# A change to a kernel

A Trainium2 kernel in Tile for eight cores. Each change is traced through the code before it is run; then its result is given, and at the end why.

## The inputs

From the reference program:

~~~python
D_MODEL = 1024
BATCH = 1
SEQ = 256
DEPTH = 2
N_A_LAYERS = DEPTH // 2
N_B_LAYERS = DEPTH - N_A_LAYERS
A_CHUNK = 128
A_GROUPS = 8
A_WIDTH = 2 * D_MODEL
A_GROUP_DIM = A_WIDTH // A_GROUPS
B_HEADS = 16
B_HEAD_DIM = D_MODEL // B_HEADS
B_BLOCK = 256
B_TOPK = 3
B_QCHUNK = 32
N_EXPERTS = 64
TOP_K = 8
N_GROUPS = 8
TOPK_GROUPS = 4
EXPERT_DIM = 256
SHARED_DIM = 256
ROUTED_SCALE = 2.5
MOE_ROW_BLOCK = 128
RMS_EPS = 1e-6
LN_EPS = 1e-5
NEG_INF = -1e30
kernel_name = 'hybrid_gmlp_moba_moe_yoco'
_drawn_inputs = setup_float32
def setup_float32(seed: int = 0) -> dict:
    key = jax.random.key(0)
    ks = jax.random.split(key, 32)
    f32 = jnp.float32
    def nrm(k, shape, s):
        return jax.random.normal(k, shape, f32) * s
    D = D_MODEL
    return {
        'x': nrm(ks[0], (BATCH, SEQ, D), 1.0),
        'c': nrm(ks[1], (BATCH, D), 1.0),
        'ada_w': nrm(ks[2], (DEPTH, D, 6 * D), 0.2 * D ** -0.5),
        'ada_b': nrm(ks[3], (DEPTH, 6 * D), 0.02),
        'norm_mix': 1.0 + nrm(ks[4], (DEPTH, D), 0.02),
        'norm_ffn': 1.0 + nrm(ks[5], (DEPTH, D), 0.02),
        'a_w_in': nrm(ks[6], (N_A_LAYERS, D, 2 * A_WIDTH), D ** -0.5),
        'a_b_in': nrm(ks[7], (N_A_LAYERS, 2 * A_WIDTH), 0.02),
        'a_ln_g': 1.0 + nrm(ks[8], (N_A_LAYERS, A_WIDTH), 0.02),
        'a_ln_b': nrm(ks[9], (N_A_LAYERS, A_WIDTH), 0.02),
        'a_w_s': nrm(ks[10], (N_A_LAYERS, A_GROUPS, A_CHUNK, A_CHUNK), 0.5 * A_CHUNK ** -0.5),
        'a_b_s': 1.0 + nrm(ks[11], (N_A_LAYERS, A_GROUPS, A_CHUNK), 0.02),
        'a_w_out': nrm(ks[12], (N_A_LAYERS, A_WIDTH, D), A_WIDTH ** -0.5),
        'kv_norm': 1.0 + nrm(ks[13], (D,), 0.02),
        'kv_ada_w': nrm(ks[14], (D, 2 * D), 0.2 * D ** -0.5),
        'kv_ada_b': nrm(ks[15], (2 * D,), 0.02),
        'kv_w_k': nrm(ks[16], (D, D), D ** -0.5),
        'kv_w_v': nrm(ks[17], (D, D), D ** -0.5),
        'b_w_q': nrm(ks[18], (N_B_LAYERS, D, D), D ** -0.5),
        'b_w_o': nrm(ks[19], (N_B_LAYERS, D, D), D ** -0.5),
        'moe_router': nrm(ks[20], (DEPTH, D, N_EXPERTS), D ** -0.5),
        'moe_bias': nrm(ks[21], (DEPTH, N_EXPERTS), 0.01),
        'moe_w_gate': nrm(ks[22], (DEPTH, N_EXPERTS, D, EXPERT_DIM), D ** -0.5),
        'moe_w_up': nrm(ks[23], (DEPTH, N_EXPERTS, D, EXPERT_DIM), D ** -0.5),
        'moe_w_down': nrm(ks[24], (DEPTH, N_EXPERTS, EXPERT_DIM, D), EXPERT_DIM ** -0.5),
        'sh_w_gate': nrm(ks[25], (DEPTH, D, SHARED_DIM), D ** -0.5),
        'sh_w_up': nrm(ks[26], (DEPTH, D, SHARED_DIM), D ** -0.5),
        'sh_w_down': nrm(ks[27], (DEPTH, SHARED_DIM, D), SHARED_DIM ** -0.5),
        'final_norm': 1.0 + nrm(ks[28], (D,), 0.02),
    }
def setup_float32(seed=0):
    import zlib
    import numpy as np
    out = dict(_drawn_inputs(seed))
    spreads = {}
    factors = {'norm_mix': 8.0,
     'norm_ffn': 3.374,
     'a_b_in': 8.0,
     'a_ln_g': 8.0,
     'a_ln_b': 8.0,
     'a_b_s': 8.0,
     'kv_norm': 8.0,
     'kv_ada_w': 3.145,
     'kv_ada_b': 8.0,
     'final_norm': 2.739}
    for name, (base, spread) in spreads.items():
        noise = np.random.default_rng([zlib.crc32(name.encode()), seed]).standard_normal(out[name].shape)
        drawn = base * np.exp(spread * noise) if base else spread * noise
        out[name] = __import__('jax').numpy.asarray(drawn.astype(out[name].dtype))
    for name, factor in factors.items():
        out[name] = (out[name] * factor).astype(out[name].dtype)
    return out
def setup_inputs():
    return {k: jnp.asarray(v).astype(jnp.bfloat16) for k, v in setup_float32(0).items()}
~~~

## The kernel

This version passes the check below. Lines that stand in the diff are not repeated here, as marked.

~~~python
from contextlib import ExitStack
from concourse import mybir, bass
BF = mybir.dt.bfloat16
F16 = mybir.dt.float16
F32 = mybir.dt.float32
AF = mybir.ActivationFunctionType
ALU = mybir.AluOpType
# ... lines 8 to 14 stand in the diff
        "ada_w": (None, W, None),
        "kv_ada_w": (W, None),
        "a_ln_g": (None, W),
        "a_ln_b": (None, W),
        "a_w_s": (None, W, None, None),
        "a_b_s": (None, W, None),
        "a_w_out": (None, W, None),
        "kv_w_k": (None, W),
        "kv_w_v": (None, W),
        "b_w_q": (None, None, W),
        "b_w_o": (None, W, None),
        "moe_w_gate": (None, W, None, None),
        "moe_w_up": (None, W, None, None),
        "moe_w_down": (None, W, None, None),
        "sh_w_gate": (None, None, W),
        "sh_w_up": (None, None, W),
        "sh_w_down": (None, W, None),
    }
def kernel(tc, ins, outs):
    nc = tc.nc
    es = ExitStack()
    with es:
        cst = es.enter_context(tc.tile_pool(name="cst", bufs=1))
        exp = es.enter_context(tc.tile_pool(name="exp", bufs=NEXP))
        wk = es.enter_context(tc.tile_pool(name="wk", bufs=2))
        ps = es.enter_context(tc.tile_pool(name="ps", bufs=4, space=bass.MemoryType.PSUM))
        pacc = es.enter_context(tc.tile_pool(name="pacc", bufs=1, space=bass.MemoryType.PSUM))
        def T(shape, dt, name):
            return cst.tile(shape, dt, name=name)
        adaA_d = T([128, 8, 16], F32, "adaA_d")
# ... lines 45 to 59 stand in the diff
            inc = cc.remote_dma_broadcast_einops(dst[:], src, remote_sem=s, repeat="R p f -> S p R f")
            cc.wait_inc(s, inc, acquire=[dst[:]])
        def agk(dst, src):
            s = next(semi)
            inc = cc.remote_dma_broadcast_einops(dst[:].rearrange("p k (r t) -> p k r t", r=8), src, remote_sem=s, repeat="R p k f -> S p k R f")
            cc.wait_inc(s, inc, acquire=[dst[:]])
        def a2a(dst, src):
            s = next(semi)
            inc = cc.remote_dma_broadcast_einops(dst[:], src, remote_sem=s, rearrange="R p S f -> S p R f")
            cc.wait_inc(s, inc, acquire=[dst[:]])
        chain = []
# ... lines 71 to 136 stand in the diff
            u = t[:, 2048:4096].rearrange("p (k f) -> p k f", k=8)
            d = t[:, 4096:6144].rearrange("p (f n) -> p f n", f=2)
            bulk(g, ins["moe_w_gate"][l, e].rearrange("(k p) f -> p k f", p=128))
            bulk(u, ins["moe_w_up"][l, e].rearrange("(k p) f -> p k f", p=128))
            bulk(d, ins["moe_w_down"][l, e].rearrange("(f p) n -> p f n", p=128))
            return g, u, d
        ident = T([128, 128], F16, "ident")
        identb = T([128, 128], BF, "identb")
        onesb = T([128, 128], BF, "onesb")
        one_row = T([1, 128], BF, "one_row")
        epsc = T([128, 1], F32, "epsc")
        cmask = T([128, 128], BF, "cmask")
        sel = T([8, 8, 128], F16, "sel")
        nc.gpsimd.memset(ident[:], 0.0)
        nc.gpsimd.affine_select(out=ident[:], in_=ident[:], compare_op=ALU.not_equal, fill=1.0, base=0, pattern=[[-1, 128]], channel_multiplier=1)
        nc.vector.memset(onesb[:], 1.0)
        nc.vector.memset(one_row[:], 1.0)
        nc.vector.memset(epsc[:], 1e-6)
        mhalf = T([128, 1], F32, "mhalf")
        nc.vector.memset(mhalf[:], -0.5)
        nc.vector.tensor_copy(out=identb[:], in_=ident[:])
        nc.gpsimd.memset(cmask[:], 0.0)
        nc.gpsimd.affine_select(out=cmask[:], in_=cmask[:], compare_op=ALU.is_ge, fill=-1e30, base=0, pattern=[[-1, 128]], channel_multiplier=1)
        nc.gpsimd.memset(sel[:], 0.0)
        nc.gpsimd.affine_select(out=sel[:], in_=sel[:], compare_op=ALU.not_equal, fill=1.0, base=0, pattern=[[-1, 8], [0, 128]], channel_multiplier=1)
        def bank(name):
            return ps.tile([128, 512], F32, name=name, tag="bk")
        def bankh(name, dt=F16):
            return ps.tile([128, 1024], dt, name=name, tag="bk")
        p = bank("p_c")
        nc.tensor.matmul(out=p[:, 0:1], lhsT=crow[:], rhs=one_row[:, 0:1], start=True, stop=True)
        cth = T([128, 1], F32, "cth")
        ccol = T([128, 1], F32, "ccol")
        csil = T([128, 1], F16, "csil")
        nc.vector.tensor_copy(out=ccol[:], in_=p[:, 0:1])
        nc.scalar.activation(out=cth[:], in_=ccol[:], func=AF.Tanh, scale=0.5)
        nc.vector.tensor_scalar(out=cth[:], in0=cth[:], scalar1=0.5, scalar2=0.5, op0=ALU.mult, op1=ALU.add)
        nc.vector.tensor_mul(out=csil[:], in0=cth[:], in1=ccol[:])
        def ada_part(dst_sb, wtile, c0, n, o0=0):
# ... lines 176 to 185 stand in the diff
        vc = T([128, 166], F32, "vc")
        nc.vector.tensor_copy(out=vc[:], in_=p[:, 0:166])
        V2 = 128
        mod = T([128, 112], F32, "mod")
        def ada_sum(dst, c0, n, bias0):
            t = wk.tile([128, 64], F32, name=f"as{c0}", tag="adas")
            nc.vector.tensor_reduce(out=t[:, 0:n], in_=dst[:].rearrange("p r c -> p c r"), axis=AX.X, op=ALU.add)
            if isinstance(bias0, int):
                nc.vector.tensor_add(out=mod[:, c0 : c0 + n], in0=t[:, 0:n], in1=vc[:, bias0 : bias0 + n])
            else:
                for a, b0, m in bias0:
                    nc.vector.tensor_add(out=mod[:, c0 + a : c0 + a + m], in0=t[:, a : a + m], in1=vc[:, b0 : b0 + m])
# ... lines 198 to 209 stand in the diff
        h0 = early[0][:, 4096:6144].bitcast(F16).rearrange("p (t d) -> p t d", t=8)
        for half in range(2):
            p = bankh(f"p_x{half}")
            pv = p[:].rearrange("p (k t) -> p k t", k=4)
            for kk in range(4):
                k = half * 4 + kk
                for t in range(2):
                    nc.tensor.transpose(out=pv[:, kk, t * 128 : (t + 1) * 128], in_=xn[:, t, k * 128 : (k + 1) * 128], identity=ident[:])
            for kk in range(4):
                k = half * 4 + kk
                if kk % 2 == 0:
                    nc.vector.tensor_scalar(out=h0[:, k, :], in0=pv[:, kk, :], scalar1=Amix[:, k : k + 1], scalar2=mod[:, k : k + 1], op0=ALU.mult, op1=ALU.add)
                else:
                    nc.scalar.activation(out=h0[:, k, :], in_=pv[:, kk, :], func=AF.Identity, scale=Amix[:, k : k + 1], bias=mod[:, k : k + 1])
        xT = T([128, 8, 32], F32, "xT")
        p = bankh("p_xo", BF)
        for k in range(8):
            nc.tensor.transpose(out=p[:, k * 32 : (k + 1) * 32], in_=xo[:, k * 128 : (k + 1) * 128], identity=identb[0:32, 0:32])
        nc.vector.tensor_copy(out=xT[:].rearrange("p k t -> p (k t)"), in_=p[:, 0:256])
        wT = T([128, 128], BF, "wT")
        p = bankh("p_ws", BF)
        nc.tensor.transpose(out=p[:, 0:128], in_=wsr[:], identity=identb[:])
        nc.vector.tensor_copy(out=wT[:], in_=p[:, 0:128])
        nc.gpsimd.affine_select(out=wT[:], in_=wT[:], compare_op=ALU.is_ge, fill=0.0, base=0, pattern=[[1, 128]], channel_multiplier=-1)
        Cb = T([128, 2, 128], F32, "Cb")
        p = bank("p_cb")
        for d in range(2):
            nc.tensor.matmul(out=p[:, d * 128 : (d + 1) * 128], lhsT=Lb[:, d * 128 : (d + 1) * 128], rhs=wT[:], start=True, stop=False)
            nc.tensor.matmul(out=p[:, d * 128 : (d + 1) * 128], lhsT=one_row[:], rhs=bsrow[:], start=False, stop=True)
        nc.vector.tensor_copy(out=Cb[:].rearrange("p a b -> p (a b)"), in_=p[:, 0:256])
        v = T([128, 2, 256], F32, "v")
        bst = T([128, 2, 6], F32, "bst")
        for t in range(2):
            p = bank(f"p_gv{t}")
            for k in range(8):
# ... lines 245 to 252 stand in the diff
            for k in range(8):
                nc.tensor.matmul(out=p[:, 0:256], lhsT=winu[:, k, d * 128 : (d + 1) * 128], rhs=h0[:, k, :], start=(k == 0), stop=(k == 7))
            nc.scalar.activation(out=u[:, d, :], in_=p[:, 0:256], func=AF.Gelu_apprx_tanh, bias=vc[:, V2 + 36 + d : V2 + 37 + d])
        vn = T([128, 2, 256], F16, "vn")
        mv = T([128, 2, 2], F32, "mv")
        rs2 = T([128, 2], F32, "rs2")
        for t in range(2):
            bnc = wk.tile([128, 8, 6], F32, name=f"bnc{t}", tag="bnc")
            nc.vector.tensor_copy(out=bnc[:], in_=bn_d[:, :, t * 6 : (t + 1) * 6])
            nc.vector.bn_aggr(out=mv[:, t, :], in_=bnc[:])
            nc.vector.tensor_scalar(out=rs2[:, t : t + 1], in0=mv[:, t, 1:2], scalar1=1e-5, scalar2=None, op0=ALU.add)
            nc.gpsimd.tensor_tensor(out=rs2[:, t : t + 1], in0=rs2[:, t : t + 1], in1=mhalf[:], op=ALU.pow)
            nc.vector.tensor_scalar(out=vn[:, t, :], in0=v[:, t, :], scalar1=mv[:, t, 0:1], scalar2=rs2[:, t : t + 1], op0=ALU.subtract, op1=ALU.mult)
        y = T([128, 2, 256], F16, "y")
        for d in range(2):
            p = bank(f"p_sv{d}")
            for t in range(2):
                nc.tensor.matmul(out=p[:, t * 128 : (t + 1) * 128], lhsT=vn[:, t, d * 128 : (d + 1) * 128], rhs=wT[:], start=True, stop=True)
            tmp = wk.tile([128, 2, 128], F32, name=f"svt{d}", tag="svt")
            nc.vector.scalar_tensor_tensor(
                out=tmp[:], in0=p[:, 0:256].rearrange("p (a b) -> p a b", a=2), scalar=vc[:, V2 + 32 + d : V2 + 33 + d],
                in1=Cb[:, d : d + 1, :].broadcast_to([128, 2, 128]), op0=ALU.mult, op1=ALU.add)
            nc.vector.tensor_mul(out=y[:, d, :], in0=tmp[:].rearrange("p a b -> p (a b)"), in1=u[:, d, :])
        adaB_s = T([128, 32], F32, "adaB_s")
        ada_part(adaB_s, adw, 16, 32)
        ag(adaB_d, adaB_s[:])
# ... lines 279 to 294 stand in the diff
            for r in range(8):
                nc.tensor.matmul(out=p[:, 0:256], lhsT=ident[:], rhs=dst[:, r, :], start=(r == 0), stop=(r == 7))
            x2 = T([128, 8, 32], F32, f"xT{i}")
            nc.vector.tensor_add(out=x2[:].rearrange("p k t -> p (k t)"), in0=p[:, 0:256], in1=xT_cur[0][:].rearrange("p k t -> p (k t)"))
            xT_cur[0] = x2
        xT_cur = [xT]
        pacc_t = pacc.tile([128, 2048], F32, name="acc_g", tag="acc")
        for D in range(8):
            for d in range(2):
                nc.tensor.matmul(out=pacc_t[:, D * 256 : (D + 1) * 256], lhsT=wout[:, d, D * 128 : (D + 1) * 128], rhs=y[:, d, :], start=(d == 0 and D % 2 == 0), stop=(d == 1), skip_group_check=True)
        evac_gate(lambda D: pacc_t[:, D * 256 : (D + 1) * 256], 16, po[0])
        exchange(rs_d[0], 0, po[0])
        def rms_bc(i):
            x = xT_cur[0]
            sq = wk.tile([128, 8, 32], BF, name=f"sq{i}", tag="sq")
            nc.vector.tensor_mul(out=sq[:], in0=x[:], in1=x[:])
            p = bank(f"p_ss{i}")
            for k in range(8):
                nc.tensor.matmul(out=p[:, 0:32], lhsT=onesb[:], rhs=sq[:, k, :], start=(k == 0), stop=(k == 7))
            rs = wk.tile([128, 32], F32, name=f"rs{i}", tag="rsr")
            nc.scalar.activation(out=rs[:], in_=p[:, 0:32], func=AF.Ln, scale=1.0 / 1024, bias=epsc[:])
            nc.scalar.activation(out=rs[:], in_=rs[:], func=AF.Exp, scale=-0.5)
# ... lines 317 to 393 stand in the diff
                for k in range(8):
                    nc.tensor.matmul(out=p[0:32, j * 256 : (j + 1) * 256], lhsT=w[:, k, :], rhs=hv[:, k], start=(k == 0), stop=(k == 7))
            sga = T([32, 256], F16, f"sga{l}")
            sact = T([32, 256], F16, f"sact{l}")
            nc.scalar.activation(out=sga[:], in_=p[0:32, 0:256], func=AF.Silu)
            nc.vector.tensor_mul(out=sact[:], in0=sga[:], in1=p[0:32, 256:512])
            acc = pacc.tile([128, 2048], F32, name=f"acc{l}", tag="acc")
            for D in range(8):
                nc.tensor.matmul(out=acc[:, D * 256 : (D + 1) * 256], lhsT=shd[l][:, D * 128 : (D + 1) * 128], rhs=sact[:], start=(D % 2 == 0), stop=False, skip_group_check=True)
            for e in range(8):
                g, uu, d = wts[e]
                pg = bank(f"p_g{l}{e}")
                pu = bank(f"p_u{l}{e}")
                for w, pp in ((g, pg), (uu, pu)):
                    for f in range(2):
                        for k in range(8):
                            nc.tensor.matmul(out=pp[:, f * 256 : (f + 1) * 256], lhsT=w[:, k, f * 128 : (f + 1) * 128], rhs=hv[:, k], start=(k == 0), stop=(k == 7))
                sg = wk.tile([128, 2, 256], F16, name=f"sg{l}{e}", tag="sg")
                a1 = wk.tile([128, 2, 256], F16, name=f"a1{l}{e}", tag="a1")
                nc.scalar.activation(out=sg[:].rearrange("p a b -> p (a b)"), in_=pg[:], func=AF.Silu)
                nc.gpsimd.tensor_mul(out=sg[:], in0=sg[:], in1=Wb[:, e : e + 1, :].broadcast_to([128, 2, 256]))
                nc.vector.tensor_mul(out=a1[:].rearrange("p a b -> p (a b)"), in0=sg[:].rearrange("p a b -> p (a b)"), in1=pu[:])
                for D in range(8):
                    for f in range(2):
# ... lines 418 to 439 stand in the diff
        ag(adaC_d, adaC_s[:])
        ada_sum(adaC_d, 48, 64, [(0, 48, 48), (48, V2, 16)])
        nc.vector.scalar_tensor_tensor(out=Affn[1][:], in0=mod[:, 80:88], scalar=1.0, in1=vc[:, 120:128], op0=ALU.add, op1=ALU.mult)
        Aq = T([128, 8], F32, "Aq")
        Akv = T([128, 8], F32, "Akv")
        nc.vector.scalar_tensor_tensor(out=Aq[:], in0=mod[:, 56:64], scalar=1.0, in1=vc[:, 104:112], op0=ALU.add, op1=ALU.mult)
        nc.vector.scalar_tensor_tensor(out=Akv[:], in0=mod[:, 104:112], scalar=1.0, in1=vc[:, V2 + 16 : V2 + 24], op0=ALU.add, op1=ALU.mult)
        B16 = T([128, 16], F16, "B16")
        nc.vector.tensor_copy(out=B16[:, 0:8], in_=mod[:, 48:56])
        nc.vector.tensor_copy(out=B16[:, 8:16], in_=mod[:, 96:104])
        wf = {}
        p = bank("p_qb")
        qb = T([128, 3], F32, "qb")
        for j, (nm, A, b0) in enumerate((("q", Aq, 0), ("k", Akv, 8), ("v", Akv, 8))):
            f = T([128, 8, 128], F16, f"wf{nm}")
            nc.gpsimd.tensor_mul(out=f[:], in0=qkvo[nm][:], in1=A[:].unsqueeze(2).broadcast_to([128, 8, 128]))
            wf[nm] = f
            for k in range(8):
                nc.tensor.matmul(out=p[:, j : j + 1], lhsT=qkvo[nm][:, k, :], rhs=B16[:, b0 + k : b0 + k + 1], start=(k == 0), stop=(k == 7))
        nc.vector.tensor_copy(out=qb[:], in_=p[:, 0:3])
        xnn = norm_mod(2, None, None)
        agk(ag_d[1], xnn[:])
        xv = ag_d[1][:]
        qk = {}
        for j, nm in enumerate(("q", "k")):
            p = bank(f"p_{nm}")
            for k in range(8):
                nc.tensor.matmul(out=p[:, 0:256], lhsT=wf[nm][:, k, :], rhs=xv[:, k], start=(k == 0), stop=(k == 7))
            t = T([128, 256], F16, f"{nm}T")
            nc.vector.tensor_scalar(out=t[:], in0=p[:, 0:256], scalar1=qb[:, j : j + 1], scalar2=None, op0=ALU.add)
            qk[nm] = t
        vt = T([128, 2, 128], F16, "vt")
        p = bank("p_vt")
        for t in range(2):
            for k in range(8):
                nc.tensor.matmul(out=p[:, t * 128 : (t + 1) * 128], lhsT=xv[:, k, 128 * t : 128 * t + 128], rhs=wf["v"][:, k, :], start=(k == 0), stop=(k == 7))
        nc.vector.tensor_copy(out=vt[:].rearrange("p a b -> p (a b)"), in_=p[:, 0:256])
        po_o = bank("p_oT")
        nmx = T([128, 4], F32, "nmx")
        psum_ = T([128, 4], F32, "psums")
        for hh in range(2):
            for qt in range(2):
                n = 128 * (qt + 1)
                c = hh * 2 + qt
                sl = slice(hh * 64, hh * 64 + 64)
                p = bank(f"p_s{c}")
                nc.tensor.matmul(out=p[:, 0:n], lhsT=qk["q"][sl, qt * 128 : (qt + 1) * 128], rhs=qk["k"][sl, 0:n], start=True, stop=False, skip_group_check=True)
                nc.tensor.matmul(out=p[:, n - 128 : n], lhsT=identb[:], rhs=cmask[:], start=False, stop=True, skip_group_check=True)
                nc.vector.tensor_reduce(out=nmx[:, c : c + 1], in_=p[:, 0:n], axis=AX.X, op=ALU.max)
                nc.vector.tensor_scalar(out=nmx[:, c : c + 1], in0=nmx[:, c : c + 1], scalar1=-0.125, scalar2=None, op0=ALU.mult)
                P = wk.tile([128, 256], F16, name=f"P{c}", tag="P", bufs=4)
                nc.scalar.activation(out=P[:, 0:n], in_=p[:, 0:n], func=AF.Exp, scale=0.125, bias=nmx[:, c : c + 1], accum_out=psum_[:, c : c + 1])
                nc.vector.reciprocal(out=psum_[:, c : c + 1], in_=psum_[:, c : c + 1])
                nc.vector.tensor_scalar(out=P[:, 0:n], in0=P[:, 0:n], scalar1=psum_[:, c : c + 1], scalar2=None, op0=ALU.mult)
                pt = bankh(f"p_pt{c}")
                for j in range(qt + 1):
                    nc.tensor.transpose(out=pt[:, j * 128 : (j + 1) * 128], in_=P[:, j * 128 : (j + 1) * 128], identity=ident[:])
                PT = wk.tile([128, 256], F16, name=f"PT{c}", tag="PT", bufs=4)
                nc.vector.tensor_copy(out=PT[:, 0:n], in_=pt[:, 0:n])
                for j in range(qt + 1):
                    nc.tensor.matmul(out=po_o[sl, qt * 128 : (qt + 1) * 128], lhsT=vt[:, j, sl], rhs=PT[:, j * 128 : (j + 1) * 128], start=(j == 0), stop=(j == qt), skip_group_check=True)
        oT = T([128, 256], F16, "oT")
        nc.vector.tensor_scalar(out=oT[:], in0=po_o[:, 0:256], scalar1=qb[:, 2:3], scalar2=None, op0=ALU.add)
        acc = pacc.tile([128, 2048], F32, name="acc_o", tag="acc")
        for D in range(8):
# ... lines 505 to 511 stand in the diff
            nc.tensor.transpose(out=p[0:32, k * 128 : (k + 1) * 128], in_=o[:, k, :], identity=ident[:])
        ob = T([32, 1024], BF, "ob")
        nc.vector.tensor_copy(out=ob[:], in_=p[0:32, :])
        ag(fin_d, ob[:])
        nc.sync.dma_start(out=outs[0][0].rearrange("(r p) d -> p r d", p=32), in_=fin_d)
~~~

## The check

Each version is built for the chip and then run in the instruction-level simulator with its race detector on. The run must end, and the outputs must be finite and agree with the reference within bounds. A version can fail by a data race, a semaphore race, a deadlock, NaN or inf, wrong values, a read of memory that it has not written, or a refusal by the build. The simulator fills memory that was never written with NaN and refuses most reads of bytes that still belong to an earlier tile. Tile gives a tile its slot at its first write; tiles of one tag take their slots in the order in which the code first writes them, while other ready work may be reordered; a deadlock over slots is found when the kernel is built.

## Change 1, to the kernel above

~~~diff
--- before.py
+++ after.py
@@ -8,7 +8,7 @@
 AX = mybir.AxisListType
 W = ("core_a", "core_b", "hbm")
 G = [list(range(8))]
-NEXP = 6
+NEXP = 9
 def input_shard_spec():
     return {
         "c": (None, W),
@@ -45,15 +45,15 @@
         adaB_d = T([128, 8, 32], F32, "adaB_d")
         adaC_d = T([128, 8, 64], F32, "adaC_d")
         bn_d = T([128, 8, 12], F32, "bn_d")
+        wt_d = [T([8, 8, 32], F16, f"wt_d{l}") for l in range(2)]
         XB = T([128, 4, 2048], F16, "XB")
-        XC = T([128, 3, 2048], F16, "XC")
         def xv_(t, i):
             return t[:, i, :].rearrange("p (a b) -> p a b", a=8)
-        ag_d = [xv_(XB, 0), xv_(XB, 1), xv_(XC, 0)]
-        rs_d = [xv_(XB, 2), xv_(XB, 3), xv_(XC, 1), xv_(XC, 2)]
+        ag_d = [xv_(XB, 0), xv_(XB, 1), xv_(XB, 0)]
+        rs_d = [xv_(XB, 2), xv_(XB, 3), xv_(XB, 2), xv_(XB, 3)]
         fin_d = XB[0:32].rearrange("p a b -> p (a b)").bitcast(BF).rearrange("p (r d) -> p r d", r=8)
-        shared = [adaA_d, adaB_d, adaC_d, bn_d, XB, XC]
-        cc = es.enter_context(tc.collective(replica_groups=G, shared_outs=[t[:] for t in shared], sems=12))
+        shared = [adaA_d, adaB_d, adaC_d, bn_d, *wt_d, XB]
+        cc = es.enter_context(tc.collective(replica_groups=G, shared_outs=[t[:] for t in shared], sems=14))
         semi = iter(cc.sems)
         def ag(dst, src):
             s = next(semi)
@@ -71,66 +71,65 @@
         def load(out, in_, q=None):
             i = (q or nc.sync).dma_start(out=out, in_=in_)
             return i
+        SYNC = mybir.DependencyInfo(mybir.DependencyClass.Sync, mybir.DependencyReason.DATA)
+        NOSYNC = mybir.DependencyInfo(mybir.DependencyClass.NoSync, mybir.DependencyReason.DATA)
+        gates = []
+        def gate(inst):
+            gates.append(inst)
         def bulk(out, in_):
             i = nc.sync.dma_start(out=out, in_=in_)
-            if len(chain) >= 3:
-                tc.add_manual_dep(i.ins, chain[-3].ins.name, mybir.DependencyInfo(mybir.DependencyClass.Sync, mybir.DependencyReason.DATA), reason="pace")
+            for g in gates:
+                tc.add_manual_dep(i.ins, g.ins.name, SYNC, reason="pace")
+            gates.clear()
+            if chain:
+                tc.add_manual_dep(i.ins, chain[-1].ins.name, NOSYNC, reason="order")
             chain.append(i)
             return i
         crow = T([1, 128], BF, "crow")
-        load(crow[:], ins["c"][:, :])
+        bulk(crow[:], ins["c"][:, :])
         early = [exp.tile([128, 6144], BF, name=f"early{i}", tag="ex") for i in range(2)]
+        adw = exp.tile([128, 6144], BF, name="adw0", tag="ex")
+        adw_src = ins["ada_w"][0]
+        bulk(adw[:, 0:2048], adw_src[:, 0:2048])
         xt = early[0][:, 0:2048].rearrange("p (t d) -> p t d", t=2)
         bulk(xt, ins["x"][0].rearrange("(t p) d -> p t d", p=128))
         vec1 = T([128, 128], BF, "vec1")
         load(vec1[0:96, :], ins["ada_b"].rearrange("l (r c) -> (l r) c", c=128), nc.scalar)
         load(vec1[96:112, :], ins["norm_mix"].rearrange("l (r c) -> (l r) c", c=128), nc.scalar)
         load(vec1[112:128, :], ins["norm_ffn"].rearrange("l (r c) -> (l r) c", c=128), nc.scalar)
-        adw = exp.tile([128, 6144], BF, name="adw0", tag="ex")
-        adw_src = ins["ada_w"][0]
-        bulk(adw[:, 0:2048], adw_src[:, 0:2048])
         pid_sp = nc.sync.partition_id()
         w_in = ins["a_w_in"][0].rearrange("(k p) n -> p k n", p=128)
         winu = early[1][:, 0:2048].rearrange("p (k n) -> p k n", k=8)
         winv = early[1][:, 2048:4096].rearrange("p (k n) -> p k n", k=8)
-        bulk(winv, w_in[:, :, bass.ds(pid_sp * 256 + 2048, 256)])
-        bulk(winu, w_in[:, :, bass.ds(pid_sp * 256, 256)])
+        wout = early[1][:, 4096:6144].rearrange("p (k n) -> p k n", k=2)
         vec2 = T([38, 128], BF, "vec2")
+        b_in = ins["a_b_in"][0].rearrange("(r c) -> r c", c=128)
+        bulk(vec2[36:38, :], b_in[bass.ds(pid_sp * 2, 2), :])
+        bvrow = T([1, 256], BF, "bvrow")
+        bulk(bvrow[:], ins["a_b_in"][:, bass.ds(pid_sp * 256 + 2048, 256)])
         load(vec2[0:16, :], ins["kv_ada_b"].rearrange("(r c) -> r c", c=128), nc.scalar)
         load(vec2[16:24, :], ins["kv_norm"].rearrange("(r c) -> r c", c=128), nc.scalar)
         load(vec2[24:32, :], ins["final_norm"].rearrange("(r c) -> r c", c=128), nc.scalar)
         load(vec2[32:34, :], ins["a_ln_g"][0].rearrange("(r c) -> r c", c=128), nc.scalar)
         load(vec2[34:36, :], ins["a_ln_b"][0].rearrange("(r c) -> r c", c=128), nc.scalar)
-        b_in = ins["a_b_in"][0].rearrange("(r c) -> r c", c=128)
-        load(vec2[36:38, :], b_in[bass.ds(pid_sp * 2, 2), :])
-        bvrow = T([1, 256], BF, "bvrow")
-        load(bvrow[:], ins["a_b_in"][:, bass.ds(pid_sp * 256 + 2048, 256)])
+        wsr = T([128, 128], BF, "wsr")
+        bsrow = T([1, 128], BF, "bsrow")
+        Lb = T([128, 256], BF, "Lb")
         xo = T([32, 1024], BF, "xo")
-        load(xo[:], ins["x"][0, bass.ds(pid_sp * 32, 32), :])
-        wsr = T([128, 128], BF, "wsr")
-        load(wsr[:], ins["a_w_s"][0, 0], nc.scalar)
-        bsrow = T([1, 128], BF, "bsrow")
-        load(bsrow[:], ins["a_b_s"][0], nc.scalar)
-        Lb = T([128, 256], BF, "Lb")
-        load(Lb[:], ins["a_ln_b"][0:1, :].broadcast_to([128, 256]), nc.scalar)
-        wout = early[1][:, 4096:6144].rearrange("p (k n) -> p k n", k=2)
-        bulk(wout, ins["a_w_out"][0].rearrange("(d p) n -> p d n", p=128))
-        bulk(adw[:, 2048:6144], adw_src[:, 2048:6144])
         rt, mbias, shg, shu, shd = [], [], [], [], []
         for l in range(2):
             r = T([128, 8, 64], BF, f"rt{l}")
-            b = T([128, 64], BF, f"mb{l}")
+            b = T([32, 64], BF, f"mb{l}")
             sg = T([128, 8, 32], BF, f"shg{l}")
             su = T([128, 8, 32], BF, f"shu{l}")
             sd = T([32, 1024], BF, f"shd{l}")
             rt.append(r), mbias.append(b), shg.append(sg), shu.append(su), shd.append(sd)
         def load_moe_small(l):
-            load(rt[l][:], ins["moe_router"][l].rearrange("(k p) n -> p k n", p=128))
-            load(mbias[l][:], ins["moe_bias"][l : l + 1, :].broadcast_to([128, 64]))
-            load(shg[l][:], ins["sh_w_gate"][l].rearrange("(k p) n -> p k n", p=128))
-            load(shu[l][:], ins["sh_w_up"][l].rearrange("(k p) n -> p k n", p=128))
-            load(shd[l][:], ins["sh_w_down"][l])
-        load_moe_small(0)
+            bulk(rt[l][:], ins["moe_router"][l].rearrange("(k p) n -> p k n", p=128))
+            bulk(mbias[l][:], ins["moe_bias"][l : l + 1, :].broadcast_to([32, 64]))
+            bulk(shg[l][:], ins["sh_w_gate"][l].rearrange("(k p) n -> p k n", p=128))
+            bulk(shu[l][:], ins["sh_w_up"][l].rearrange("(k p) n -> p k n", p=128))
+            bulk(shd[l][:], ins["sh_w_down"][l])
         def load_expert(l, e):
             t = exp.tile([128, 6144], BF, name=f"ex{l}{e}", tag="ex")
             g = t[:, 0:2048].rearrange("p (k f) -> p k f", k=8)
@@ -176,10 +175,18 @@
             p = bank(f"p_ada{c0}")
             for j in range(n):
                 nc.tensor.matmul(out=p[:, j : j + 1], lhsT=wtile[:, (c0 + j) * 128 : (c0 + j + 1) * 128], rhs=csil[:], start=True, stop=True)
-            nc.vector.tensor_copy(out=dst_sb[:, o0 : o0 + n], in_=p[:, 0:n])
+            return nc.vector.tensor_copy(out=dst_sb[:, o0 : o0 + n], in_=p[:, 0:n])
         adaA_s = T([128, 16], F32, "adaA_s")
-        ada_part(adaA_s, adw, 0, 16)
+        g0 = ada_part(adaA_s, adw, 0, 16)
         ag(adaA_d, adaA_s[:])
+        gate(g0)
+        bulk(winv, w_in[:, :, bass.ds(pid_sp * 256 + 2048, 256)])
+        bulk(winu, w_in[:, :, bass.ds(pid_sp * 256, 256)])
+        bulk(wsr[:], ins["a_w_s"][0, 0])
+        bulk(bsrow[:], ins["a_b_s"][0])
+        bulk(Lb[:], ins["a_ln_b"][0:1, :].broadcast_to([128, 256]))
+        bulk(xo[:], ins["x"][0, bass.ds(pid_sp * 32, 32), :])
+        bulk(adw[:, 2048:4096], adw_src[:, 2048:4096])
         p = bankh("p_v1", BF)
         nc.tensor.transpose(out=p[:, 0:128], in_=vec1[:], identity=identb[:])
         nc.tensor.transpose(out=p[:, 128:166], in_=vec2[:], identity=identb[0:38, 0:38])
@@ -198,12 +205,16 @@
         ada_sum(adaA_d, 0, 16, 0)
         Amix = T([128, 8], F32, "Amix")
         nc.vector.scalar_tensor_tensor(out=Amix[:], in0=mod[:, 8:16], scalar=1.0, in1=vc[:, 96:104], op0=ALU.add, op1=ALU.mult)
+        junk = T([128, 1024], BF, "junk")
+        junk2 = T([128, 1024], BF, "junk2")
         xn = early[0][:, 2048:4096].bitcast(F16).rearrange("p (t d) -> p t d", t=2)
         ssx = T([128, 2], F32, "ssx")
         rsx = T([128, 2], F32, "rsx")
         for t in range(2):
-            junk = wk.tile([128, 1024], BF, name=f"junk{t}", tag="junk")
-            nc.scalar.activation(out=junk[:], in_=xt[:, t, :], func=AF.Square, accum_out=ssx[:, t : t + 1])
+            if t == 0:
+                nc.scalar.activation(out=junk[:], in_=xt[:, t, :], func=AF.Square, accum_out=ssx[:, t : t + 1])
+            else:
+                nc.vector.scalar_tensor_tensor(out=junk2[:], in0=xt[:, t, :], scalar=1.0, in1=xt[:, t, :], op0=ALU.mult, op1=ALU.mult, accum_out=ssx[:, t : t + 1])
             nc.vector.tensor_scalar(out=rsx[:, t : t + 1], in0=ssx[:, t : t + 1], scalar1=1.0 / 1024, scalar2=1e-6, op0=ALU.mult, op1=ALU.add)
             nc.gpsimd.tensor_tensor(out=rsx[:, t : t + 1], in0=rsx[:, t : t + 1], in1=mhalf[:], op=ALU.pow)
             nc.vector.tensor_scalar(out=xn[:, t, :], in0=xt[:, t, :], scalar1=rsx[:, t : t + 1], scalar2=None, op0=ALU.mult)
@@ -245,8 +256,12 @@
                 nc.tensor.matmul(out=p[:, 0:256], lhsT=h0[:, k, t * 128 : (t + 1) * 128], rhs=winv[:, k, :], start=(k == 0), stop=False)
             nc.tensor.matmul(out=p[:, 0:256], lhsT=one_row[:], rhs=bvrow[:], start=False, stop=True)
             nc.scalar.activation(out=v[:, t, :], in_=p[:, 0:256], func=AF.Gelu_apprx_tanh)
-            nc.vector.bn_stats(out=bst[:, t, :], in_=v[:, t, :])
+            gb = nc.vector.bn_stats(out=bst[:, t, :], in_=v[:, t, :])
         ag(bn_d, bst[:].rearrange("p a b -> p (a b)"))
+        gate(gb)
+        bulk(adw[:, 4096:6144], adw_src[:, 4096:6144])
+        bulk(wout, ins["a_w_out"][0].rearrange("(d p) n -> p d n", p=128))
+        load_moe_small(0)
         u = T([128, 2, 256], F16, "u")
         for d in range(2):
             p = bank(f"p_gu{d}")
@@ -279,16 +294,19 @@
         ada_sum(adaB_d, 16, 32, 16)
         Affn = [T([128, 8], F32, f"Affn{l}") for l in range(2)]
         nc.vector.scalar_tensor_tensor(out=Affn[0][:], in0=mod[:, 32:40], scalar=1.0, in1=vc[:, 112:120], op0=ALU.add, op1=ALU.mult)
-        po = [T([128, 8, 8, 32], F16, f"po{i}") for i in range(2)]
-        npo = [0]
-        def evac_gate(src_of, gcol, dst):
+        po1 = T([128, 8, 8, 32], F16, "po")
+        po = [po1, po1]
+        def evac_gate(src_of, gcol, dst, post=None):
+            last = {}
             for D in range(8):
                 o = dst[:, :, D, :]
                 i = src_of(D).rearrange("p (s t) -> p s t", s=8)
                 if D % 2 == 0:
-                    nc.vector.tensor_scalar(out=o, in0=i, scalar1=mod[:, gcol + D : gcol + D + 1], scalar2=None, op0=ALU.mult)
+                    last[0] = nc.vector.tensor_scalar(out=o, in0=i, scalar1=mod[:, gcol + D : gcol + D + 1], scalar2=None, op0=ALU.mult)
                 else:
-                    nc.scalar.activation(out=o, in_=i, func=AF.Copy, scale=mod[:, gcol + D : gcol + D + 1])
+                    last[1] = nc.scalar.activation(out=o, in_=i, func=AF.Copy, scale=mod[:, gcol + D : gcol + D + 1])
+            gate(last[0])
+            gate(last[1])
         def exchange(dst, i, pv):
             a2a(dst, pv[:].rearrange("p s k t -> p s (k t)"))
             p = bank(f"p_rs{i}")
@@ -317,77 +335,76 @@
             return rs
         def bck(col):
             return col.unsqueeze(2).broadcast_to([128, 8, 32])
-        def norm_mod(i, A, B):
+        def norm_mod(i, A, B, f32=False):
             x = xT_cur[0]
             rs = rms_bc(i)
             h = T([128, 8, 32], F16, f"hn{i}")
-            t1 = wk.tile([128, 8, 32], F32, name=f"nm{i}", tag="nm")
+            src = x
             if A is not None:
-                nc.vector.tensor_mul(out=t1[:], in0=x[:], in1=bck(A))
-                src = t1
-            else:
-                src = x
+                src = wk.tile([128, 8, 32], F32, name=f"nm{i}", tag="nm", bufs=1)
+                nc.gpsimd.tensor_mul(out=src[:], in0=x[:], in1=bck(A))
             rb = rs[:].unsqueeze(1).broadcast_to([128, 8, 32])
-            if B is not None:
-                t2 = wk.tile([128, 8, 32], F32, name=f"nm2{i}", tag="nm2")
-                nc.vector.tensor_mul(out=t2[:], in0=src[:], in1=rb)
-                nc.vector.tensor_add(out=h[:], in0=t2[:], in1=bck(B))
-            else:
+            if B is None:
                 nc.vector.tensor_mul(out=h[:], in0=src[:], in1=rb)
-            return h
-        pid_v = nc.vector.partition_id()
-        def moe(l, agd, rsd, i, wts):
-            h = norm_mod(i, Affn[l][:], mod[:, 48 * l + 24 : 48 * l + 32])
+                return h
+            t2 = wk.tile([128, 8, 32], F32, name=f"nm2{i}", tag="nm2", bufs=1)
+            nc.vector.tensor_mul(out=t2[:], in0=src[:], in1=rb)
+            gate(nc.vector.tensor_add(out=h[:], in0=t2[:], in1=bck(B)))
+            h32 = wk.tile([128, 8, 32], F32, name=f"h32{i}", tag="h32", bufs=1)
+            nc.gpsimd.tensor_add(out=h32[:], in0=t2[:], in1=bck(B))
+            return h, h32
+        def moe(l, agd, rsd, i, wts, after_h, after_w):
+            h, h32 = norm_mod(i, Affn[l][:], mod[:, 48 * l + 24 : 48 * l + 32], f32=True)
             agk(agd, h[:])
+            after_h()
             hv = agd[:]
+            rt32 = wk.tile([128, 8, 64], F32, name=f"rt32{l}", tag="rt32", bufs=1)
+            nc.gpsimd.tensor_copy(out=rt32[:], in_=rt[l][:])
             pr = bank(f"p_rt{l}")
-            for t in range(2):
-                for k in range(8):
-                    nc.tensor.matmul(out=pr[:, t * 64 : (t + 1) * 64], lhsT=hv[:, k, 128 * t : 128 * t + 128], rhs=rt[l][:, k, :], start=(k == 0), stop=(k == 7))
-            b2 = T([128, 64], F32, f"b2_{l}")
-            nc.vector.tensor_scalar(out=b2[:], in0=mbias[l][:], scalar1=2.0, scalar2=1.0, op0=ALU.mult, op1=ALU.add)
-            th = T([128, 2, 64], F32, f"th{l}")
-            nc.scalar.activation(out=th[:].rearrange("p a b -> p (a b)"), in_=pr[:, 0:128], func=AF.Tanh, scale=0.5)
-            c2 = T([128, 2, 64], F32, f"c2{l}")
-            s2 = T([128, 2, 64], F32, f"s2{l}")
-            nc.vector.tensor_add(out=c2[:], in0=th[:], in1=b2[:].unsqueeze(1).broadcast_to([128, 2, 64]))
-            nc.vector.tensor_scalar(out=s2[:], in0=th[:], scalar1=1.0, scalar2=None, op0=ALU.add)
-            m1 = T([128, 16], F32, f"m1{l}")
-            m2 = T([128, 16], F32, f"m2{l}")
-            eq = T([128, 16, 8], F32, f"eq{l}")
-            c2g = c2[:].rearrange("p a (g e) -> p (a g) e", e=8)
+            for k in range(8):
+                nc.tensor.matmul(out=pr[0:32, 0:64], lhsT=h32[:, k, :], rhs=rt32[:, k, :], start=(k == 0), stop=(k == 7))
+            b2 = T([32, 64], F32, f"b2_{l}")
+            nc.gpsimd.tensor_scalar(out=b2[:], in0=mbias[l][:], scalar1=2.0, scalar2=1.0, op0=ALU.mult, op1=ALU.add)
+            th = T([32, 64], F32, f"th{l}")
+            nc.scalar.activation(out=th[:], in_=pr[0:32, 0:64], func=AF.Tanh, scale=0.5)
+            c2 = T([32, 64], F32, f"c2{l}")
+            s2 = T([32, 64], F32, f"s2{l}")
+            nc.vector.tensor_add(out=c2[:], in0=th[:], in1=b2[:])
+            nc.gpsimd.tensor_scalar(out=s2[:], in0=th[:], scalar1=1.0, scalar2=None, op0=ALU.add)
+            m1 = T([32, 8], F32, f"m1{l}")
+            m2 = T([32, 8], F32, f"m2{l}")
+            eq = T([32, 8, 8], F32, f"eq{l}")
+            c2g = c2[:].rearrange("p (g e) -> p g e", e=8)
             nc.vector.tensor_reduce(out=m1[:], in_=c2g, axis=AX.X, op=ALU.max)
-            nc.vector.tensor_tensor(out=eq[:], in0=c2g, in1=m1[:].unsqueeze(2).broadcast_to([128, 16, 8]), op=ALU.is_equal)
+            nc.vector.tensor_tensor(out=eq[:], in0=c2g, in1=m1[:].unsqueeze(2).broadcast_to([32, 8, 8]), op=ALU.is_equal)
             nc.vector.scalar_tensor_tensor(out=eq[:], in0=eq[:], scalar=-1e30, in1=c2g, op0=ALU.mult, op1=ALU.add)
             nc.vector.tensor_reduce(out=m2[:], in_=eq[:], axis=AX.X, op=ALU.max)
             nc.vector.tensor_add(out=m1[:], in0=m1[:], in1=m2[:])
-            Wm = T([128, 2, 64], F32, f"Wm{l}")
-            mx = T([128, 4, 8], F32, f"mx{l}")
-            pen = T([128, 16], F32, f"pen{l}")
-            den = T([128, 2], F32, f"den{l}")
-            for t in range(2):
-                g8 = m1[:, t * 8 : (t + 1) * 8]
-                nc.vector.max(out=mx[:, t, :], in_=g8)
-                pt = pen[:, t * 8 : (t + 1) * 8]
-                nc.vector.tensor_scalar(out=pt, in0=g8, scalar1=mx[:, t, 3:4], scalar2=1.0, op0=ALU.is_ge, op1=ALU.subtract)
-                ct = c2[:, t, :].rearrange("p (g e) -> p g e", e=8)
-                nc.vector.scalar_tensor_tensor(out=ct, in0=pt.unsqueeze(2).broadcast_to([128, 8, 8]), scalar=1e30, in1=ct, op0=ALU.mult, op1=ALU.add)
-                nc.vector.max(out=mx[:, 2 + t, :], in_=c2[:, t, :])
-                nc.vector.scalar_tensor_tensor(out=Wm[:, t, :], in0=c2[:, t, :], scalar=mx[:, 2 + t, 7:8], in1=s2[:, t, :], op0=ALU.is_ge, op1=ALU.mult, accum_out=den[:, t : t + 1])
+            Wm = T([32, 64], F32, f"Wm{l}")
+            mx = T([32, 2, 8], F32, f"mx{l}")
+            pen = T([32, 8], F32, f"pen{l}")
+            den = T([32, 1], F32, f"den{l}")
+            nc.vector.max(out=mx[:, 0, :], in_=m1[:])
+            nc.vector.tensor_scalar(out=pen[:], in0=m1[:], scalar1=mx[:, 0, 3:4], scalar2=1.0, op0=ALU.is_ge, op1=ALU.subtract)
+            nc.vector.scalar_tensor_tensor(out=c2g, in0=pen[:].unsqueeze(2).broadcast_to([32, 8, 8]), scalar=1e30, in1=c2g, op0=ALU.mult, op1=ALU.add)
+            nc.vector.max(out=mx[:, 1, :], in_=c2[:])
+            nc.vector.scalar_tensor_tensor(out=Wm[:], in0=c2[:], scalar=mx[:, 1, 7:8], in1=s2[:], op0=ALU.is_ge, op1=ALU.mult, accum_out=den[:])
             nc.vector.reciprocal(out=den[:], in_=den[:])
-            Wl = T([128, 2, 8], F16, f"Wl{l}")
-            for t in range(2):
-                nc.vector.tensor_scalar(out=Wl[:, t, :], in0=Wm[:, t, bass.ds(pid_v * 8, 8)], scalar1=den[:, t : t + 1], scalar2=2.5, op0=ALU.mult, op1=ALU.mult)
+            Wl = T([32, 64], F16, f"Wl{l}")
+            nc.vector.tensor_scalar(out=Wl[:], in0=Wm[:], scalar1=den[:], scalar2=2.5, op0=ALU.mult, op1=ALU.mult)
             p = bankh(f"p_wt{l}")
-            for t in range(2):
-                nc.tensor.transpose(out=p[0:8, t * 128 : (t + 1) * 128], in_=Wl[:, t, :], identity=ident[:])
-            WT = T([8, 256], F16, f"WT{l}")
-            nc.vector.tensor_copy(out=WT[:], in_=p[0:8, 0:256])
-            Wb = T([128, 8, 256], F16, f"Wb{l}")
+            for S in range(8):
+                nc.tensor.transpose(out=p[0:8, S * 32 : (S + 1) * 32], in_=Wl[:, S * 8 : (S + 1) * 8], identity=ident[0:32, 0:32])
+            wts_s = T([8, 8, 32], F16, f"wts{l}")
+            gate(nc.vector.tensor_copy(out=wts_s[:].rearrange("p a b -> p (a b)"), in_=p[0:8, 0:256]))
+            a2a(wt_d[l], wts_s[:])
+            after_w()
+            WT = wt_d[l][:].rearrange("p a b -> p (a b)")
+            Wb = wk.tile([128, 8, 256], F16, name=f"Wb{l}", tag="Wb", bufs=1)
             for e2 in range(4):
                 p = bank(f"p_wb{l}{e2}")
                 for j in range(2):
-                    nc.tensor.matmul(out=p[:, j * 256 : (j + 1) * 256], lhsT=sel[:, 2 * e2 + j, :], rhs=WT[:], start=True, stop=True)
+                    nc.tensor.matmul(out=p[:, j * 256 : (j + 1) * 256], lhsT=sel[:, 2 * e2 + j, :], rhs=WT, start=True, stop=True)
                 nc.vector.tensor_copy(out=Wb[:, 2 * e2 : 2 * e2 + 2, :].rearrange("p a b -> p (a b)"), in_=p[:, :])
             p = bank(f"p_sh{l}")
             for j, w in enumerate((shg[l], shu[l])):
@@ -418,22 +435,31 @@
                         nc.tensor.matmul(out=acc[:, D * 256 : (D + 1) * 256], lhsT=d[:, f, D * 128 : (D + 1) * 128], rhs=a1[:, f, :], start=False, stop=(e == 7 and f == 1), skip_group_check=True)
             evac_gate(lambda D: acc[:, D * 256 : (D + 1) * 256], 48 * l + 40, po[(i) % 2])
             exchange(rsd, i, po[i % 2])
-        w0 = [load_expert(0, e) for e in range(8)]
-        adw1 = exp.tile([128, 6144], BF, name="adw1", tag="ex")
-        kvw = T([128, 2048], BF, "kvw")
-        bulk(adw1[:, 0:4096], ins["ada_w"][1][:, 0:4096])
-        bulk(adw1[:, 4096:6144], ins["ada_w"][1][:, 4096:6144])
-        bulk(kvw[:], ins["kv_ada_w"][:, :])
-        qkvo = {}
-        for nm, src in (("q", ins["b_w_q"][0]), ("k", ins["kv_w_k"]), ("v", ins["kv_w_v"])):
-            t = T([128, 8, 128], BF, f"w{nm}")
-            bulk(t[:], src.rearrange("(k p) n -> p k n", p=128))
-            qkvo[nm] = t
-        wo = T([128, 1024], BF, "wo")
-        bulk(wo[:], ins["b_w_o"][0])
-        load_moe_small(1)
-        moe(0, ag_d[0], rs_d[1], 1, w0)
-        w1 = [load_expert(1, e) for e in range(8)]
+        w0, w1 = [], []
+        later = {}
+        def after_h0():
+            w0.append(load_expert(0, 0))
+        def after_w0():
+            for e in range(1, 8):
+                w0.append(load_expert(0, e))
+            adw1 = exp.tile([128, 6144], BF, name="adw1", tag="ex")
+            bulk(adw1[:, 0:4096], ins["ada_w"][1][:, 0:4096])
+            bulk(adw1[:, 4096:6144], ins["ada_w"][1][:, 4096:6144])
+            at = exp.tile([128, 6144], BF, name="attw", tag="ex")
+            bulk(at[:, 0:2048], ins["kv_ada_w"][:, :])
+            for j, (nm, src) in enumerate((("q", ins["b_w_q"][0]), ("k", ins["kv_w_k"]), ("v", ins["kv_w_v"]))):
+                t = at[:, 2048 + j * 1024 : 3072 + j * 1024].rearrange("p (k n) -> p k n", k=8)
+                bulk(t, src.rearrange("(k p) n -> p k n", p=128))
+                later[nm] = t
+            bulk(at[:, 5120:6144], ins["b_w_o"][0])
+            later["o"] = at[:, 5120:6144]
+            later["kv"] = at[:, 0:2048]
+            later["ada"] = adw1
+            load_moe_small(1)
+        moe(0, ag_d[0], rs_d[1], 1, w0, after_h0, after_w0)
+        gates.clear()
+        adw1, kvw, qkvo, wo = later["ada"], later["kv"], later, later["o"]
+        w1 += [load_expert(1, e) for e in range(8)]
         adaC_s = T([128, 64], F32, "adaC_s")
         ada_part(adaC_s, adw1, 0, 48)
         ada_part(adaC_s, kvw, 0, 16, 48)
@@ -505,7 +531,7 @@
             nc.tensor.matmul(out=acc[:, D * 256 : (D + 1) * 256], lhsT=wo[:, D * 128 : (D + 1) * 128], rhs=oT[:], start=True, stop=True)
         evac_gate(lambda D: acc[:, D * 256 : (D + 1) * 256], 48 + 16, po[0])
         exchange(rs_d[2], 2, po[0])
-        moe(1, ag_d[2], rs_d[3], 3, w1)
+        moe(1, ag_d[2], rs_d[3], 3, w1, lambda: gates.clear(), lambda: gates.clear())
         o = norm_mod(4, vc[:, V2 + 24 : V2 + 32], None)
         p = bankh("p_fin")
         for k in range(8):
~~~

### Trace

1. Diff hunks in order.
 - `NEXP` 6→9: pool tag `ex`, 12 KiB per slot.
 - `wt_d` ×2 is added and `XC` removed. `ag_d[2]`→XB slice 0, `rs_d[2]`→slice 2, `rs_d[3]`→slice 3. `fin_d` keeps its lines. Sems 12→14.
 - `bulk` takes gates (Sync) plus a NoSync chain. Loads move: `adw` is first written before `xt`, and `wout`, `wsr`, `xo` and the small MoE loads come later. `mb` becomes [32,64].
 - `ada_part` returns its copy, which gates `winv` and what follows.
 - `junk`/`junk2` become constants; the square of t=1 moves to VectorE.
 - `gb` gates the rest of `adw`, `wout` and the MoE small loads.
 - `po` becomes one tile; `evac_gate` adds gates.
 - `norm_mod` gains `h32`; the router works on the 32 local tokens in fp32, and weights travel by `a2a` into `wt_d`.
 - Experts load through callbacks; attention weights share tile `attw`.

2. Semaphores. Uses in order: adaA, bn, adaB, a2a 0, agk 0, wt 0, a2a 1, adaC, agk 1, a2a 2, agk 2, wt 1, a2a 3, fin. That is 14, and `sems=14`. Each transfer has its own semaphore, so no other increment can fill its wait.

3. Slots of `ex`, by first write: adw0, early0, early1, ex00…ex05 make 9. ex06, ex07 and adw1 need the slots of adw0, early0 and early1. Those are last read by `ada_part(adaB_s, …)`, the `winu` matmuls and the acc_g matmuls on `wout`, all before moe(0) and needing no later load. `attw` needs ex00, freed after expert 0's down matmuls. Could `load_moe_small(1)`, stuck behind it, stall moe(0)? No: moe(0) uses layer 0's small loads, chained earlier. ex10…ex16 follow ex01…ex07, and ex17 needs adw1, released by `ada_part(adaC_s, adw1, 0, 48)`, whose data is already ahead in the chain. No cycle.

4. Gates. `g0` needs `crow` and `adw[:, 0:2048]`, both chained before `winv`. `gb` needs winv and bvrow, both earlier. The first ex00 load waits for acc_g's last evacuations and h; the first ex01 load waits for the `wts_s` copy, which needs `rt[0]` and `mbias[0]`, earlier in the chain. Leftovers meet `gates.clear()`. The chain runs forward only.

5. Moved loads and names. `w0` is empty when handed to `moe`, holds ex00 after `after_h()` and eight entries after `after_w()`, before `wts[e]`. `later` supplies "q", "k", "v", "o", "kv" and "ada" before use. `wsr`, `bsrow`, `Lb` and `xo` are written ahead of their transposes and matmuls in code order, which Tile's dependencies keep. `norm_mod(2, None, None)` and `norm_mod(4, …, None)` return a single h, as their callers expect.

6. Router arithmetic. `pr[0:32, 0:64]` takes lhsT `h32[:, k, :]` (128×32) and rhs `rt32[:, k, :]` (128×64), both fp32, k=0..7, one bank. m1 is [32,8]; `mx[:, 0, 3:4]` is the fourth group, `mx[:, 1, 7:8]` the eighth expert. Transpose S=0 writes `p[0:8, 0:32]`, S=3 `p[0:8, 96:128]`, S=7 `p[0:8, 224:256]`. Core S gets experts 8S..8S+7 from every R, so `wt_d` holds (expert, R, t), the same token order r·32+t as `agk`. The old `pid_v * 8` slice is replaced consistently.

7. Operands. The new GpSimd operations (`src`, `h32`, `rt32`, `b2`, `s2`) touch SBUF only; the Trainium skill's PSUM page bars GpSimd from PSUM, and `th` is SBUF written by ScalarE. `junk2`'s sum goes to fp32 `ssx`, in the form already used with `den`. VectorE inputs start at partition 0.

8. Space. +36 KiB for `ex`; −12 XC, −4 po, −4 kvw, −6 qkvo, −2 wo, −4 Wb, with a few KiB either way elsewhere. Net growth is about 5 KiB or less; the full total is not summed here.

9. `po` sharing. Evacuation i+1 writes the tile that a2a i reads as its source. Both are local accesses of one tile, which Tile tracks, and the old `po[0]` was already used twice.

10. Reuse of receive slices, where a peer writes and the local core reads. Can a fast core overwrite what a slow core still reads?
 - Slice 0: agk 2 over agk 0. A sender must have finished a2a 2, hence received every core's share, which comes after that core's moe(0) reads through x2 and `xnn`. Ordered.
 - Slice 2: a2a 2 over a2a 0. A sender needs every core's agk 1 data, made after that core's exchange 0. Ordered.
 - Slice 3: a2a 3 over a2a 1. Likewise ordered by agk 1.

11. `fin_d = XB[0:32]…` covers 8192 two-byte elements per partition, 1024 per rank r. Ranks 0–1 land in slice 0, 2–3 in slice 1, 4–5 in slice 2, 6–7 in slice 3. Slices 0 to 2 were last read before each core sent its a2a 3 share, and every sender of `ob` has waited for all those shares. Ordered.

12. Slice 3 is now `rs_d[3]`. Each core reads it in exchange 3 by `nc.tensor.matmul(out=p[:, 0:256], lhsT=ident[:], rhs=dst[:, r, :], …)`, after its own wait. Rank 6, once its own a2a 3 is in, runs `norm_mod(4, …)`, the transposes and `ag(fin_d, ob[:])`, writing partitions 0–31 of slice 3 on core 0. What does rank 6 hold from core 0? Core 0's a2a 3 share, sent before core 0 reads its slice 3. No transfer lies between that read and rank 6's write. Before the change `rs_d[3]` was `XC`, disjoint from `fin_d`; removing XC removed the separation.

13. Could something hidden order them? `cc.wait_inc(s, inc, acquire=[dst[:]])` acts at the receiver on arrival. Collectives do have ready signals that peers wait for; whether one is sent per transfer, after the last local read of `dst`, is not printed. The Trainium skill's architecture page has engines synchronise only through semaphores, and the only semaphore shown here counts arrivals.

14. Weighing. Build, slots, gates, shapes and routing close. What stays open is remote writes from ranks 6 and 7 into XB slice 3 beside the exchange 3 matmuls of slower cores. The forecast is a data race at the final gather; a ready handshake inside the collective would let the version pass.

Verdict before the run: it fails with a data race (chance of passing: 40 in 100).

### Result

The version failed with a data race.

~~~text
concourse.bass_interp.WorkerRaceCondition: Worker process crashed during simulation: 1 (exit code 1), 2 (exit code 1), 3 (exit code 1), 4 (exit code 1), 5 (exit code 1), 6 (exit code 1), 7 (exit code 1), 8 (exit code 1)
Worker 1 raised bass_rust.RaceCondition: Multi-core race on XB_115: prior op issued by core 0, current op issued by core 7 (detected on core 0)
WRITE(XB_115) without proper synchronization with prior op READ(XB_115) which is core 0 PE instruction #2384, but this WRITE is only synchronized with core 0 PE instructions through #2372.
Prior Instruction I-1966 :  PE Matmult out=[dt.float32@p_rs3_1960_set:[[512, 128], [1, 256]]] in=[dt.float16@XB_115_set+7424:[[8192, 128], [1, 256]], dt.float16@ident_155_set:[[128, 128], [1, 128]]] start_tensor_calc=False stop_tensor_calc=False tile_size=(128, 128) tile_position=(0, 0) ldweights=False  layer=timed_kernel
Current Instruction I-2000 :  PL RemoteDMABroadcastHostgenTriggerAnt wait:S[DVE_88]>=163 out=[dt.bfloat16@XB_115_set:[[8192, 32], [1, 8192]]] in=[dt.bfloat16@ob_1998_set:[[1024, 32], [1, 1024]]] contiguous_bytes=2048 remote_sem=114 remote_sem_name=collective_13_88 local_sem_update=SyncUpdate(sync_type='semaphore', id=129, ant_name='DMAHOSTGEN2_88', update_mode='sem-add-imm', update_value=16, update_reg=None) src_stride_d=0 src_stride_i=262144 src_stride_j=0 dst_stride_s=2048 dst_stride_i=262144 dst_stride_j=0 dim_i=32 dim_j=1 dst_shared=False cce=0 cce_dtype=0 replica_group_size=8 port_peer_on [cut]
Prior Instruction Traceback:
File "kernel.py", line 534, in kernel
moe(1, ag_d[2], rs_d[3], 3, w1, lambda: gates.clear(), lambda: gates.clear())
File "kernel.py", line 437, in moe
exchange(rsd, i, po[i % 2])
File "kernel.py", line 314, in exchange
nc.tensor.matmul(out=p[:, 0:256], lhsT=ident[:], rhs=dst[:, r, :], start=(r == 0), stop=(r == 7))
~~~

## Trying a fix

Step 12 found this. Core 7's `ag(fin_d, ob[:])` (I-2000) covers elements 7168 to 8191; core 0's I-1966 reads 7424 onward, `rs_d[3]` at r=5. The write knows PE through #2372, not #2384. `rs_d[3]` needs shared bytes outside `fin_d`, as before.

~~~diff
--- before.py
+++ after.py
@@ -48,10 +48,11 @@
         wt_d = [T([8, 8, 32], F16, f"wt_d{l}") for l in range(2)]
         XB = T([128, 4, 2048], F16, "XB")
+        XC = T([128, 1, 2048], F16, "XC")
         def xv_(t, i):
             return t[:, i, :].rearrange("p (a b) -> p a b", a=8)
         ag_d = [xv_(XB, 0), xv_(XB, 1), xv_(XB, 0)]
-        rs_d = [xv_(XB, 2), xv_(XB, 3), xv_(XB, 2), xv_(XB, 3)]
+        rs_d = [xv_(XB, 2), xv_(XB, 3), xv_(XB, 2), xv_(XC, 0)]
         fin_d = XB[0:32].rearrange("p a b -> p (a b)").bitcast(BF).rearrange("p (r d) -> p r d", r=8)
-        shared = [adaA_d, adaB_d, adaC_d, bn_d, *wt_d, XB]
+        shared = [adaA_d, adaB_d, adaC_d, bn_d, *wt_d, XB, XC]
         cc = es.enter_context(tc.collective(replica_groups=G, shared_outs=[t[:] for t in shared], sems=14))
         semi = iter(cc.sems)
@@ -206,6 +207,6 @@
         Amix = T([128, 8], F32, "Amix")
         nc.vector.scalar_tensor_tensor(out=Amix[:], in0=mod[:, 8:16], scalar=1.0, in1=vc[:, 96:104], op0=ALU.add, op1=ALU.mult)
-        junk = T([128, 1024], BF, "junk")
-        junk2 = T([128, 1024], BF, "junk2")
+        junk = early[0][:, 4096:5120]
+        junk2 = early[0][:, 5120:6144]
         xn = early[0][:, 2048:4096].bitcast(F16).rearrange("p (t d) -> p t d", t=2)
         ssx = T([128, 2], F32, "ssx")
~~~

`fin_d` then meets only slices whose last reads feed each core's a2a 3 share, which every sender of `ob` has received. `XC` costs 4 KiB per partition in a nearly full SBUF; moving `junk` and `junk2` into the later `h0` bytes returns 4 KiB, and Tile orders the `h0` writes behind them. The printed reuses of slices 0 and 2 are ordered. The remaining risk is wrong values, which the race had kept from being compared. Chance of passing: 88 in 100.

The patched version passed the check.

The pass confirms that no race is left between the fin gather and exchange 3, and that the values agree; the patched version was not run on a chip. It cures the fault by restoring one of the three slices of `XC`. The `junk` hunk was not tested alone. The try's "needs" is too strict: separate bytes are one cure. A transfer or signal that each core sends after its exchange 3 reads, and that every sender of `ob` waits for, would order the write as well.

## Why change 1 failed

The deciding rule, from code and message: a remote write over bytes that a peer reads must be ordered after the peer's last read. A transfer or signal that the peer sends after that read gives this order, if the write is ordered after its arrival, directly or through other cores. `cc.wait_inc` makes the receiver's own later accesses of `dst` wait, and the receiver's call tells a writer nothing about the reads that the receiver makes after it.

A chip could be harmed too, though this was not run there: core 0 may still await one sender's share while core 7 has all of its own, and the printed code orders nothing between core 0's read and the overlapping write.

The trace in hindsight. The forecast was right, by the real cause. Steps 11 and 12 decided it. The message names rank 7 where step 12 followed rank 6; both overlap.

Step 4 is false in "Leftovers meet `gates.clear()`": the two gates that moe(1)'s own `evac_gate` adds come after both clearing callbacks and meet no clear. No `bulk` follows, so nothing changes.

Step 2's 14 agrees with `collective_13`, the fourteenth counted from zero. Step 13 left open a hidden ready signal; the ordering through #2372 settles that none covered this read. Its "acts at the receiver on arrival" is inexact: the call executes nothing, and the receiver's later accesses of `dst` wait for the arrivals. Step 8 did not sum the full space total. The patched version's pass covers, in the simulator, the orderings of step 11 and of step 10's slices 0 and 2; step 10's reuse of slice 3 by a2a 3 is gone from that version.

To carry over. When a change folds a separate receive buffer into one that a later broadcast overwrites, find, for each overwritten slice, a transfer or signal that the target core sends after its last read and that the later write is ordered behind, directly or through other cores. Where there is none, add one or keep the bytes apart.
